# A change to a kernel

A Trainium2 kernel in raw Bass. Each change is traced through the code before it is run; then its result is given, and at the end why.

## The inputs

From the reference program:

~~~python
D_MODEL = 1024
BATCH = 1
SEQ = 512
DEPTH = 1
CHUNK = 64
N_LEFT_CHUNKS = 8
BAND = (N_LEFT_CHUNKS + 1) * CHUNK
A_HEADS = 8
A_HEAD_DIM = 64
A_WIDTH = A_HEADS * A_HEAD_DIM
REL_CLIP = 256
B_HEADS = 8
B_HEAD_DIM = 64
B_WIDTH = B_HEADS * B_HEAD_DIM
IDX_HEADS = 8
IDX_DIM = 32
TOPK_MAX = 256
Q_BLOCK = 128
ROPE_THETA = 500000.0
ROT_DIM_B = B_HEAD_DIM // 4
ROT_DIM_IDX = IDX_DIM // 4
EPS = 1e-6
NEG = -1e30
SPLIT_SIZES = (
    A_WIDTH, A_WIDTH, A_WIDTH, A_WIDTH,
    B_WIDTH, B_HEAD_DIM, B_HEAD_DIM, B_WIDTH,
    IDX_HEADS * IDX_DIM, IDX_DIM, IDX_HEADS,
    D_MODEL, D_MODEL,
)
IN_WIDTH = sum(SPLIT_SIZES)
DEPTH_2 = 2
N_MIXERS = 2
N_A_LAYERS = (DEPTH_2 + 1) // 2
N_B_LAYERS = DEPTH_2 // 2
HG_HEADS = 6
HG_KDIM = 128
HG_VDIM = 128
HG_CHUNK = 64
HG_F = HG_HEADS * HG_KDIM
HG_V = HG_HEADS * HG_VDIM
MLA_HEADS = 6
MLA_Q_LORA = 384
MLA_KV_LORA = 256
MLA_NOPE = 128
MLA_ROPE = 64
MLA_QK = MLA_NOPE + MLA_ROPE
MLA_VDIM = 128
ROPE_THETA_2 = 10000.0
MIX_W = 768
def setup_inputs(seed=0):
    out = dict(first_inputs(seed))
    for name, value in second_inputs(seed + 1).items():
        if name != "x":
            out[name + "_2"] = value
    return out
def setup_inputs(seed=0):
    import zlib
    import numpy as np
    out = dict(_drawn_inputs(seed))
    spreads = {}
    factors = {'norm_gain': 3.452,
     'b_merge': 8.0,
     'rel_bias': 5.569,
     'mix_norm_g_2': 3.402,
     'ffn_norm_g_2': 2.84,
     'mem_norm_g_2': 8.0,
     'mem_q_norm_g_2': 8.0,
     'mem_k_norm_g_2': 8.0,
     'conv_b_2': 2.913,
     'hg_lb_logits_2': 2.902,
     'hg_out_norm_g_2': 4.622,
     'mla_qa_norm_g_2': 8.0,
     'mla_kva_norm_g_2': 8.0,
     'mla_q_norm_g_2': 8.0,
     'mla_k_norm_g_2': 8.0}
    for name, (base, spread) in spreads.items():
        noise = np.random.default_rng([zlib.crc32(name.encode()), seed]).standard_normal(out[name].shape)
        drawn = base * np.exp(spread * noise) if base else spread * noise
        out[name] = __import__('jax').numpy.asarray(drawn.astype(out[name].dtype))
    for name, factor in factors.items():
        out[name] = (out[name] * factor).astype(out[name].dtype)
    return out
~~~

## The kernel

This version passes the check below. Parts that the changes do not touch are left out, as marked.

~~~python
import itertools
from contextlib import ExitStack
import numpy as np
import concourse.bass as bass
from concourse import mybir
F32 = mybir.dt.float32
F32R = mybir.dt.float32r
I32 = mybir.dt.int32
I8 = mybir.dt.int8
ALU = mybir.AluOpType
ACT = mybir.ActivationFunctionType
P = 128
TOK = 512
# ... lines 14 to 22 left out
DH = 64
# ... lines 24 to 33 left out
SLAB = 1024
COLS = {}
def _col(name, n):
    COLS[name] = (sum(c for _, c in COLS.values()), n)
# ... lines 38 to 44 stand in the diff
class Job:
    def __init__(self, slabs, banks, kts, empties):
        self.slabs, self.banks, self.kts, self.empties = slabs, banks, kts, empties
        self.done = slabs[-1] + 1
    def bank(self, t=0):
        return PLACE[self.banks[t]]
def plan_stream():
    jobs, emptied, place, before, n, u, at_ = {}, [], [], [], 0, 0, 0
    count = {"act": 0, "dve": 0}
    latest = {}
    def add(name, nslab, nbank, kts, who, among=(0, 1, 2, 3)):
        nonlocal n, u, at_
        jobs[name] = Job(list(range(n, n + nslab)), list(range(u, u + nbank)), kts, who)
        n += nslab
        for _ in range(nbank):
            count[who] += 1
            emptied.append((who, count[who]))
            b = among[at_ % len(among)]
            at_ = at_ % len(among) + 1
# ... lines 64 to 77 left out
    at_ = 0
    for k in range(KD):
        add(f"za{k}", 1, 1, KD, "act", (2, 4))
    at_ = 0
# ... lines 82 to 99 left out
    at_ = 0
# ... lines 101 to 104 left out
    at_ = 0
# ... lines 106 to 114 left out
    assert at_ % 4 == 0
# ... lines 116 to 129 left out
    at_ = 0
    add("uv1", 1, NT, 2, "act", (4, 3, 0, 1))
    at_ = 0
# ... lines 133 to 156 left out
HEADS, GROUPS = plan_heads()
# ... lines 158 to 174 left out
def build(nc, stream, xt_in, memt_in, pars, convp, consts, rope_tabs, toep, masks8, resets, cz_in, pos_in, out):
    with ExitStack() as ctx:
        BASE = 16512
        KB = 1024
        def at(name, shape, kb, dt=F32):
            return nc.alloc_sbuf_tensor_at(name, shape, dt, offset=BASE + int(kb * KB))
        def bank(name):
            return ctx.enter_context(nc.psum_tensor(name, [P, TOK], F32))
        def sem(name):
            return ctx.enter_context(nc.semaphore(name))
# ... lines 185 to 190 left out
        CONST = at("CONST", [P, 7, P], 80)
        IDENT, ONES, BONES, ROTB, ROTI, ROTM, CHB = (CONST[:, i, :] for i in range(7))
# ... lines 193 to 201 left out
        TMP = at("TMP", [P, 2, TOK], 110)
        ST = at("ST", [P, 32], 114)
        NR = at("NR", [P, NT, 1], 114.25)
        HR = at("HR", [P, 2, 24, 1], 114.375)
        KS = at("KS", [P, 1, NT], 114.625)
        MX8 = at("MX8", [P, 8], 114.75)
        A0 = 115
# ... lines 209 to 222 left out
        VB = at("VB", [P, NT, DH], A0 + 64)
# ... lines 224 to 242 left out
        HB = at("HB", [P, HG, TOK], A0 + 0)
# ... lines 244 to 248 left out
        MSK = at("MSK", [P, 7 * DH + P], A0 + 72, I8)
        MSKI = at("MSKI", [P, 7 * DH + P], A0 + 76, I32)
# ... lines 251 to 261 left out
        QR = at("QR", [P, 3, TOK], A0 + 32)
# ... lines 263 to 267 left out
        ANG = at("ANG", [P, 3, TOK], A0 + 0)
        RQM = at("RQM", [P, 16], 114.6875)
        MS = at("MS", [P, 48], 114.8125)
        VAR, EPSV, VKV2, ROOTS, IVAR, EPSQ, EPSM, VSCALE = (MS[:, a:b] for a, b in (
            (0, 4), (4, 8), (8, 16), (16, 24), (24, 28), (28, 32), (32, 36), (36, 40)))
        CKH = at("CKH", [P, 2, TOK], A0 + 72, F32R)
        CKL = at("CKL", [P, 2, TOK], A0 + 76, F32R)
# ... lines 275 to 280 stand in the diff
        def keys_and_queries(h, m):
            return bass.AP(tensor=HKQ[:, h, :].tensor, offset=TOK * h,
                           ap=[[2 * HG * TOK, P], [2 * m, TOK // (2 * m)], [HG * TOK + m, 2], [1, m]])
        DBS = ctx.enter_context(nc.psum_tensor("DB", [P, 4, TOK], F32))
        SC = [bank(f"SC{i}") for i in range(2)]
        TB = bank("TB")
        OB = bank("OB")
        DB = [DBS[:, i, :] for i in range(4)] + [TB[:, :]]
        RB = [TB, OB]
        RH = [RS, SB[:, 1, :]]
        LOGIT = (SC[0], SC[1], TB, OB)
        RELU = (SB[:, 0, :], SB[:, 1, :], PB[:, 0, :], PB[:, 1, :])
        SUMS_AT = {"mk": (SC[0], 0), "qm0": (SC[0], 16), "hoa": (TB, 16), "hob": (TB, 32), "hoc": (TB, 40),
                   "qm1": (OB, 12), "qn": (SC[0], 28), "kn": (SC[0], 52)}
# ... lines 295 to 306 left out
        def col(name, i=0):
            c = COLS[name][0] + i
            return PAR[:, c:c + 1]
# ... lines 310 to 343 left out
        lat_ss = sem("lat_ss")
# ... lines 345 to 355 left out
        root_sq = sem("root_sq")
        sum_made = sem("sum_made")
        x_back = sem("x_back")
# ... lines 359 to 364 stand in the diff
        iacc_done = sem("iacc_done")
        qk_done = sem("qk_done")
        bm_done = sem("bm_done")
# ... lines 368 to 378 left out
        hs_sq = sem("hs_sq")
# ... lines 380 to 398 left out
        sin_done = sem("sin_done")
        sin_neg = sem("sin_neg")
        dve_chain = sem("dve_chain")
        act_chain = sem("act_chain")
        arena_free = sem("arena_free")
        gain_done = sem("gain_done")
# ... lines 405 to 423 left out
        def steps_a():
            for p in range(4):
                for i in range(NT):
                    for e in range(2):
                        r = slice(DH * e, DH * e + DH)
                        w = P * (i + 1)
                        h = 2 * p + e
                        yield dict(qk=[(QA[r, p, P * i:P * i + P], KA[r, p, 0:w])], w=w,
                                   bias=TP[:, p % 2, e, TOK - w:TOK],
                                   v=[VA[:, s, DH * h:DH * h + DH] for s in range(i + 1)],
                                   bank=OUT2[p % 2], o=OUT2[p % 2][r, P * i:P * i + P], first=(i == 0 and e == 0), last=(i == NT - 1 and e == 1),
                                   kind="a", grp=p)
        def steps_b():
            for p in range(4):
                for i in range(NT):
                    for e in range(2):
                        r = slice(DH * e, DH * e + DH)
# ... lines 441 to 590 left out
        def _(pe):
            mm = nc.tensor.matmul
# ... lines 593 to 644 left out
            def token_tiles(name, hi, lo, n, tiles=NT, xready=None):
                job = JOBS[name]
                per = job.kts // len(job.slabs)
                for j, sl in enumerate(job.slabs):
                    s = sl % SPLIT
                    for kk in range(per):
# ... lines 651 to 657 left out
                        for t in range(tiles):
# ... lines 659 to 662 left out
                            mm(o, hi(k)[:, ts], WH[:, s, c], start=(k == 0), stop=False)
                            mm(o, lo(k)[:, ts], WH[:, s, c], start=False, stop=False)
                            last = mm(o, hi(k)[:, ts], WL[:, s, c], start=False, stop=(k == job.kts - 1))
# ... lines 666 to 672 left out
            def sum_cols(o, sq, mat, start=True, stop=True, step=None):
                m, nt = mat.shape[-1], sq.shape[-1] // P
                for t in range(nt):
                    c = t * (step or m)
                    last = mm(o[:, c:c + m], sq[:, P * t:P * t + P], mat, start=start and t == 0,
                              stop=stop and t == nt - 1)
                return last
            def spread(o, src):
                for t in range(src.shape[-1] // P):
                    last = nc.tensor.transpose(o[:, P * t:P * t + P], src[:, P * t:P * t + P], IDENT)
                return last
            def norm_sum(q, n=TOK):
                pe.wait_ge(acc_done, ACC[q] + (KD - 1 if q in SQB else 1))
                if q == 3:
                    sum_cols(SC[0][:, 4:8], TMP[:, 1, 0:n], ONES[:, 0:1]).then_inc(ss_done, 1)
                else:
                    sum_cols(SC[0], PB[:, 0 if q in SQB else 2, 0:n], ONES[:, 0:1]).then_inc(ss_done, 1)
            def norm_spread(q, n=TOK):
                pe.wait_ge(rs_ready, rooted(q) + 1)
                if q == 3:
                    spread(OB, TMP[:, 0, 0:n]).then_inc(rs_spread, 1)
                else:
                    spread(SC[1], RS[:, 0:n]).then_inc(rs_spread, 1)
            def attention(seg, banks_read, beside=None, pieces=lambda k: 2 * (k >= 2), third=(), turned=()):
# ... lines 697 to 699 left out
                for k in range(n + 3):
                    if k < n:
# ... lines 702 to 708 left out
                        for a in range(len(pair[0]["qk"])):
                            for s in pair:
                                if s["kind"] == "m1" and s is pair[1]:
                                    pe.wait_ge(qk_done, s["g"])
                                last = mm(s["score"][:, 0:s["w"]], *s["qk"][a], start=(a == 0), stop=(a == len(s["qk"]) - 1))
                                if a == len(s["qk"]) - 1:
                                    last.then_inc(qk_done, 1)
                    for _ in range(pieces(k) if beside is not None else 0):
                        next(beside, None)
                    if k >= 3:
# ... lines 719 to 724 left out
                        for t in range(nv):
                            for e, s in enumerate(pair):
                                last = mm(s["o"], s["v"][t], pt[:, e, P * t:P * t + P], start=(t == 0), stop=(t == nv - 1))
                        last.then_inc(pv_done, 1)
                    if 2 <= k < n + 2:
# ... lines 730 to 733 left out
                        for wait in turned if k == 2 else ():
# ... lines 735 to 737 left out
                            for t in range(s["w"] // P):
                                last = nc.tensor.transpose(tb[:, e, P * t:P * t + P], PROB[s["g"] % 4][:, P * t:P * t + P], IDENT)
                        last.then_inc(tr_done, 1)
# ... lines 741 to 748 stand in the diff
                q0, names, m, nt = GROUPS[group]
                bank_, c0 = SUMS_AT[group]
                idxs = HEADS[names[a]][1]
                c = c0 + m * nt * a
                o, idx = bank_[:, c:c + m * nt], idxs[part]
                mat = BONES[:, 0:P:DH] if m == 2 else ONES[:, 0:1]
                sq = (TMP[:, int(names[a][2]) % 2, :] if group[:2] == "ho" else square_at(idx))[:, 0:P * nt]
                pe.wait_ge(hs_sq, idx + 1)
                if group == "qn":
                    o = bank_[:, c0 + 8 * (a // 2) + (a % 2) * (part == 0):c0 + 8 * (a // 2) + 8]
                    mat = BONES[:, 0:P:DH] if part else mat
                    sum_cols(o, sq, mat, part == 1 and a == 0, part == 0 and a == MLH - 1, 2).then_inc(hs_ss, 1)
                else:
                    sum_cols(o, sq, mat, part == 0, part == len(idxs) - 1).then_inc(hs_ss, 1)
            def head_spread(name, bank_=None):
                q = spread_of(name)
                pe.wait_ge(hs_bc, q + 1)
                if name[:2] == "kn":
                    pe.wait_ge(*((gain_done, 1) if name in ("kn0", "kn1") else (hs_done, HEADS[name][0] - 1)))
                group = name[:2] if name[:2] in GROUPS else name[:3] if name[:3] in GROUPS else name
                n = TOK if group[:2] == "ho" else P * GROUPS[group][3]
                src = HB[:, int(name[2]), :] if group[:2] == "ho" else RH[q % 2]
                if group == "mk":
                    c = slice(MEM * (q % 2), MEM * (q % 2) + MEM)
                    bank_, src = (SC[1], OB)[q // 2][:, c], RH[q // 2][:, c]
                spread(bank_ if bank_ is not None else (SC[1], OB)[q % 2], src[:, 0:n]).then_inc(hs_rb, 1)
            pe.wait_ge(zeros_set, 1)
            for _ in range(5):
                mm(OB[:, :], PT[:, 0, 0:P], PT[:, 0, :], start=True, stop=True)
# ... lines 778 to 781 left out
            pe.wait_ge(*emptied("vbiw"))
# ... lines 783 to 789 left out
            rotate(0, ROTI, IQ[:, 0, :], emptied("iq0"))
            rotate(1, ROTI, IQ[:, 1, :], emptied("iq1"))
            feature_job("qa0", xh, xl)
            rotate(2, ROTI, IK[:, :], emptied("ikb"))
            rotate(3, ROTB, KBT[:, :], emptied("ikb"))
# ... lines 795 to 797 left out
            pe.wait_ge(roped, 4)
            for i in range(1, NT):
                for four in range(IDXH // 4):
                    if n:
                        pe.wait_ge(irelu_done, n)
                    for h in range(4):
                        r = slice(IDXD * h, IDXD * h + IDXD)
                        mm(LOGIT[h][:, 0:P * (i + 1)], IQ[r, four, P * i:P * i + P], IK[r, 0:P * (i + 1)],
# ... lines 806 to 809 left out
            for g in ("qb", "ga", "gb"):
                for k in range(4):
                    feature_job(f"{g}{k}", xh, xl)
                    turned = {("ga", 2): 0, ("ga", 3): 1, ("gb", 0): 2, ("gb", 1): 3}.get((g, k))
                    if turned is not None:
                        rotate(4 + turned, ROTB, QB[:, turned, :], emptied(f"qb{turned}"))
            pe.wait_ge(irelu_done, n)
            pe.wait_ge(*emptied("ka3", dve_emptied))
            pe.wait_ge(*emptied("va"))
            gates = itertools.chain(*(feature_tiles(k, xh, xl) for k in [f"za{k}" for k in range(KD)] + ["zb0"]))
            attention(segments["ab"], [], gates, lambda k: 2 if k < 32 else 1, turned=[emptied("gb3"), (roped, 8)])
# ... lines 821 to 912 left out
            def output_spread(a):
                pe.wait_ge(*((ho_out, 4), (ho_out, 5), emptied("hg4", dve_emptied), (lv_cp, 59), (lv_cp, 60), (ho_out, 6))[a])
# ... lines 915 to 920 left out
            for h in range(HG):
                tiles = GATE_AT.get(h, [1, 2, 3, 4, 5, 7, 7, 8])
                for l in range(10):
                    if l:
                        level(h, l)
                    if h and l == 6:
                        if h == 1:
                            pe.wait_ge(*emptied("hg0", dve_emptied))
# ... lines 929 to 962 left out
            def tail(l, hi, lo, ni, inputs, jobs=range(KD)):
                for k in jobs:
                    feature_job(f"wo{l}{k}", hi, lo, inputs=inputs if k == 0 else None)
                feature_job(f"ua{l}_0", xh, xl, inputs=lambda j: emptied(f"wo{l}{j}", dve_emptied))
# ... lines 967 to 975 left out
                with pe.Fori(1, FF // 2) as it:
                    for j in range(4):
# ... lines 978 to 980 left out
                        for k in range(KD):
                            c = slice(P * k, P * k + P)
                            o = DB[j][:, :]
                            mm(o, WH[:, s, c], xh(k), start=(k == 0), stop=False)
                            mm(o, WH[:, s, c], xl(k), start=False, stop=False)
                            last = mm(o, WL[:, s, c], xh(k), start=False, stop=(k == KD - 1))
# ... lines 987 to 990 left out
                with pe.Fori(0, KD // 4) as it:
                    for j in range(4):
                        pe.wait_ge(dve_emptied, it * 4 + (d0 + j))
                        o = DB[j][:, :]
                        for k in range(FF):
# ... lines 996 to 1001 left out
                            mm(o, WH[:, s, c], GH[:, k, :], start=(k == 0), stop=False)
                            mm(o, WH[:, s, c], GL[:, k, :], start=False, stop=False)
                            last = mm(o, WL[:, s, c], GH[:, k, :], start=False, stop=(k == FF - 1))
# ... lines 1005 to 1009 left out
            feature_job("ckv0", xh, xl, inputs=lambda j: emptied(f"dn0{j}", dve_emptied))
# ... lines 1011 to 1016 left out
            pe.wait_ge(kpe_sq, 1)
            sum_cols(SC[0][:, 76:80], PB[:, 2, :], BONES[:, 0:1]).then_inc(kpe_ss, 1)
            for k in range(1, 3):
# ... lines 1020 to 1027 stand in the diff
            cq, ckv = (lambda j: CQH[:, j, :], lambda j: CQL[:, j, :]), (lambda j: CKH[:, j, :], lambda j: CKL[:, j, :])
            pe.wait_ge(*emptied("ckv1", dve_emptied))
            packed_job("ukn0", [ckv] * 4)
            pe.wait_ge(lat_acc, 2)
# ... lines 1032 to 1038 stand in the diff
            pe.wait_ge(*emptied("cq2", dve_emptied))
            packed_job("uqr0", [cq] * 2)
            key_sums(4, 5)
# ... lines 1042 to 1060 stand in the diff
            pe.drain().then_inc(arena_free, 1)
            for k in range(2, 4):
                head_sum("qn", k)
            for k in range(4, 6):
                head_spread(f"kn{k}")
            token_job("uv0", *ckv, 384)
            for k in range(4, 6):
                head_sum("qn", k)
            values = token_tiles("uv1", *ckv, 384)
            next(values)
            pe.wait_ge(roped, 12)
# ... lines 1072 to 1078 left out
            attention(segments["lm"], [emptied("uv0")], itertools.chain(values, output),
                      lambda k: 1 if k == 0 else 2 * (k > n), [(qn_sum, 1), (hs_done, HEADS["kn5"][0] + 1)], [emptied("uv1")])
# ... lines 1081 to 1084 left out
        def _(act):
            A = nc.scalar.activation
            split_next = [0]
            def high(n, turn=0, turns=0):
                if n >= SPLIT:
                    act.wait_ge(slab_used, turn * turns + (n - SPLIT + 1))
                act.wait_ge(raw_in[n % RING], turn * (16 * turns // RING) + 16 * (n // RING + 1))
# ... lines 1092 to 1103 left out
            def evac(name, dst, func=ACT.Copy, t=0, width=TOK, **kw):
                job_ready(name)
                A(dst, DB[JOBS[name].bank(t)][:, 0:width], func, **kw).then_inc(act_emptied, 1)
            def norm_squares(ni, src, ready, n=TOK, tiles=range(KD)):
                for k in tiles:
                    ready(k)
                    if k >= 3:
                        act.wait_ge(acc_done, ACC[ni] + k - 2)
                    A(SQ[:, k % 2, 0:n] if k else PB[:, 0, 0:n], src(k), ACT.Square).then_inc(sq_done, 1)
            def norm_std(ni, n=TOK):
# ... lines 1114 to 1116 left out
                if ni == 3:
                    act.wait_ge(root_sq, 1)
                    A(ST[:, 12:16], ST[:, 4:8], ACT.Sqrt, scale=1.0 / D, bias=col("eps")).then_inc(std_done, 1)
                    return
                A(NR[:, 0:n // P, 0], SC[0][:, 0:n // P], ACT.Sqrt, scale=1.0 / D, bias=col("eps")).then_inc(std_done, 1)
            def late_tile(k, dk, b, gain, final=None):
                act.wait_ge(sum_made, k + 1)
                A(flat(XH[:, dk, :]), DB[b][:, :], ACT.Identity, scale=gain)
                A(SQ[:, b % 2, :], DB[b][:, :], ACT.Square)
                if final is not None:
                    A(PB[:, b % 2, :], DB[b][:, :], ACT.Square, scale=final)
                    A(flat(X[:, dk, :]), DB[b][:, :], ACT.Identity, scale=final).then_inc(x_back, 1)
                    return
                A(flat(X[:, dk, :]), DB[b][:, :], ACT.Copy).then_inc(x_back, 1)
            def head_square(idx, src, n=TOK):
# ... lines 1132 to 1137 left out
                A(square_at(idx)[:, 0:n], src, ACT.Square).then_inc(hs_sq, 1)
            def group_std(group, scale, eps):
# ... lines 1140 to 1145 left out
                A(HR[:, g % 2, 0:n, 0], bank_[:, c:c + n], ACT.Sqrt, scale=scale,
                  bias=col("eps", eps)).then_inc(hs_std, len(names))
# ... lines 1148 to 1185 left out
            for k in range(KD):
                act.wait_ge(x_in[k], 16)
                A(XH[:, k, :], X[:, k, :], ACT.Identity, scale=col("norm_gain", k)).then_inc(xh_done, 1)
# ... lines 1189 to 1199 left out
            turned = TB[:, :].rearrange("p (t n) -> p t n", n=P)
# ... lines 1201 to 1228 left out
            act.wait_ge(roped, 4)
# ... lines 1230 to 1235 left out
            for t in range(NT):
                A(VA[:, t, :], DB[JOBS["va"].bank(t)][:, :], ACT.Identity, scale=NR[:, t, :]).then_inc(act_emptied, 1)
# ... lines 1238 to 1249 left out
            def next_bias(s):
                done, at_ = divmod(s["g"] // 2 - 5, 4)
# ... lines 1252 to 1274 left out
            for k in range(KD):
                for a in range(3 * k, min(3 * k + 3, 2 * KD)):
                    l, j = a // KD, a % KD
                    A(MXH[:, j, MEM * l:MEM * l + MEM], memory(j), ACT.Identity, scale=col(f"mem{l}", j)).then_inc(xh_done, 1)
# ... lines 1279 to 1310 left out
            for k in range(HG):
# ... lines 1312 to 1318 left out
                A(HK[:, k, :], b[:, :], ACT.Sigmoid, scale=-1.0).then_inc(act_emptied, 1)
            for k in range(HG):
                act.wait_ge(act_emptied, EMPTIED[JOBS[f"hf{k}"].banks[0]][1])
                A(HB[:, k, :], HB[:, k, :], ACT.Ln, scale=LBC[:, 30 + k:31 + k], bias=LBC[:, 24 + k:25 + k]).then_inc(hf_ln, 1)
# ... lines 1323 to 1330 left out
            def values(k, tiles=range(NT)):
                for t in tiles:
                    A(HV[:, t, 384 * k:384 * k + 384], DB[JOBS[f"hv{k}"].bank(t)][:, 0:384], ACT.Identity,
                      scale=ST[:, 24 + t:25 + t]).then_inc(act_emptied, 1)
# ... lines 1335 to 1363 left out
            def square(use, src):
                if use >= 2:
                    act.wait_ge(hs_ss, HEADS[f"ho{use - 2}"][1][0] + 1)
                A(TMP[:, use % 2, :], src, ACT.Square).then_inc(hs_sq, 1)
# ... lines 1368 to 1370 left out
            def gate_tanh(h):
                act.wait_ge(rscaled, 2 * HG + h + 1)
                A(HGT[:, h, :], DB[JOBS[f"hg{h}"].bank()], ACT.Tanh, scale=0.5).then_inc(hg_tanh, 1)
# ... lines 1374 to 1408 left out
            def tail(l, ni):
                for k in range(KD):
                    split_past(f"wo{l}{k}")
                    late_tile(LATE[ni] + k, k, JOBS[f"wo{l}{k}"].bank(), col(f"ffn{l}", k))
# ... lines 1413 to 1415 left out
                with act.Fori(0, FF // 2) as it:
                    for jj in range(2):
                        for e, dst in ((0, SB), (1, PB)):
# ... lines 1419 to 1424 left out
                            A(dst[:, jj, :], DB[j][:, :], ACT.Identity, scale=w[:, 4 * e + 2:4 * e + 3],
# ... lines 1426 to 1439 left out
            def latent_high(name, hi, gain, sq):
                job_ready(name)
                A(hi, DB[JOBS[name].bank()], ACT.Identity, scale=gain)
                A(sq, DB[JOBS[name].bank()], ACT.Square).then_inc(lat_sq, 1)
            def evacuated(name, t=0):
                act.wait_ge(act_emptied, EMPTIED[JOBS[name].banks[t]][1])
            act.wait_ge(acc_done, ACC[5] + 1)
            for k in range(2):
                latent_high(f"ckv{k}", CKH[:, k, :], col("kva", k), SQ[:, k, :])
            job_ready("kpe")
            act.wait_ge(ss_done, 6)
# ... lines 1451 to 1457 stand in the diff
            act.wait_ge(kv_var, 1)
            A(ROOTS, VKV2, ACT.Sqrt).then_inc(kv_std, 1)
            act.wait_ge(lat_acc, 1)
            latent_high("cq2", CQH[:, 2, :], col("qa", 2), SQ[:, 1, :])
            for h in range(4):
                evac("ukn0", KN[:, h, :], t=h)
            evacuated("ukn0", 3)
            for h in range(4):
                head_square(HEADS[f"kn{h}"][1][0], KN[:, h, :])
            for h in range(4, 6):
                evac("ukn1", KN[:, h, :], t=h - 4)
            evacuated("ukn1", 1)
            evac("qm10", QM1[:, 0, :])
            for h in range(4, 6):
                head_square(HEADS[f"kn{h}"][1][0], KN[:, h, :])
            evac("qm11", QM1[:, 1, :])
# ... lines 1474 to 1479 stand in the diff
                    act.wait_ge(hs_rb, q - 1)
                    A(RH[q % 2].rearrange("p (t n) -> p t n", n=P) if q % 2 else RS[:, :].rearrange("p (t n) -> p t n", n=P),
                      HR[:, GROUPS["kn"][0] % 2, NT * h:NT * h + NT, :].broadcast_to([P, NT, P]), ACT.Copy).then_inc(hs_bc, 1)
            for k in range(3):
                job_ready(f"uqr{k // 2}")
# ... lines 1485 to 1490 stand in the diff
            act.wait_ge(qm_sum, 2)
            A(RQM[:, :], RQM[:, :], ACT.Sqrt).then_inc(hs_std, MLH + 2)
            act.wait_ge(kn_root, 1)
            act.wait_ge(kv_spread, 1)
            key_factors(0, 1)
            for k in range(3):
                for t in range(2):
                    evac(f"uqn{k}", QN[:, 2 * k + t, :], t=t)
                evacuated(f"uqn{k}", 1)
                for h in (2 * k, 2 * k + 1):
                    head_square(HEADS[f"qn{h}"][1][0], QN[:, h, :])
# ... lines 1502 to 1504 left out
            def head_values(k):
                act.wait_ge(slab_used, JOBS[f"uv{k}"].done)
                for t in range(NT):
                    A(MV[:, t, 384 * k:384 * k + 384], DB[JOBS[f"uv{k}"].bank(t)][:, 0:384], ACT.Identity,
                      scale=VSCALE[:, t:t + 1]).then_inc(act_emptied, 1)
            head_values(0)
            split_past("uv0")
            qn = HR[:, GROUPS["qn"][0] % 2, 0:24, 0]
            act.wait_ge(qn_sum, 1)
            A(qn, qn, ACT.Sqrt).then_inc(hs_std, MLH)
            def last_values(s):
                if s is segments["lm"][0][1]:
                    head_values(1)
                if s is segments["lm"][2][1]:
# ... lines 1519 to 1522 left out
        def _(dve):
            V = nc.vector
            chain = [0]
            def link(ins):
                chain[0] += 1
                ins.then_inc(dve_chain, 1)
                dve.wait_ge(dve_chain, chain[0])
# ... lines 1530 to 1545 left out
            def first_out(name, dst, scale=1.0):
                dve.wait_ge(slab_used, JOBS[name].done)
                V.scalar_tensor_tensor(dst, DB[JOBS[name].bank()], scale, ROOT0[:, :], ALU.mult, ALU.mult).then_inc(dve_emptied, 1)
            def split_out(hi, lo, src, signal=None):
                link(V.tensor_copy(hi, src))
                last = V.tensor_tensor(lo, src, hi.bitcast(F32), ALU.subtract)
                if signal is None:
# ... lines 1553 to 1563 stand in the diff
                dve.wait_ge(x_back, k + 1)
                V.scalar_tensor_tensor(flat(XL[:, dk, :]), DB[b], gain, flat(XH[:, dk, :]).bitcast(F32), ALU.mult, ALU.subtract
                                       ).then_inc(dve_emptied, 1)
# ... lines 1567 to 1576 left out
            def head_copy(group, a, dst):
# ... lines 1578 to 1580 left out
                V.tensor_copy(dst[:, 0:P * nt].rearrange("p (t n) -> p t n", n=P // m),
# ... lines 1582 to 1588 left out
            def group_out(s):
                dve.wait_ge(pv_done, s["g"] // 2 + 1)
                p, src = s["grp"], s["bank"][:, :]
                if s["kind"] in "ab":
                    gate, hi, lo = (GA, YAH, YAL) if s["kind"] == "a" else (GB, YBH, YBL)
                    t = p
                    link(V.tensor_tensor(TMP[:, 0, :], src, gate[:, p, :], ALU.mult))
                    src = TMP[:, 0, :]
# ... lines 1597 to 1599 left out
                else:
                    t = p + 6 * (s["kind"] == "m1")
                    dve.wait_ge(o_high, LATENT_OUT[t] - 10)
                    V.tensor_tensor(YL1[:, t, :], src, YH1[:, t, :].bitcast(F32), ALU.subtract).then_inc(o_out, 1)
                    return
                link(V.tensor_copy(hi[:, t, :], src))
                yield
                low = YLM[:, p, :] if s["kind"] == "m0" else lo[:, t, :]
                V.tensor_tensor(low, src, hi[:, t, :].bitcast(F32), ALU.subtract).then_inc(o_out, 1)
                if src is not s["bank"]:
                    dve.wait_ge(o_out, s["group"] + 1)
            def attention(seg, beside=None, keep=False, between=None):
# ... lines 1612 to 1621 left out
                for k in range(n + 4):
                    for _ in range(4 if beside is not None and k >= 2 else 0):
# ... lines 1624 to 1626 left out
                    if k < n:
                        for s in seg[k]:
# ... lines 1629 to 1635 left out
                            last = V.tensor_tensor_reduce(out=SHIFT[g % 4][:, 0:s["w"]], in0=s["score"][:, 0:s["w"]], in1=s["bias"],
                                                          scale=-1.0, scalar=3.0e38, op0=ALU.add, op1=ALU.min, accum_out=least)
# ... lines 1638 to 1641 left out
                            V.scalar_tensor_tensor(least, least, -1.0, s["both"], ALU.mult, ALU.mult).then_inc(bm_done, 2)
# ... lines 1643 to 1687 left out
            link(V.tensor_tensor(GAINQK, col("qn"), col("kn"), ALU.mult))
# ... lines 1689 to 1746 left out
            for k in range(KD):
# ... lines 1748 to 1751 left out
                V.tensor_tensor(TMP[:, 0, :], DB[j.bank()][:, :], ZA[:, k, :], ALU.mult).then_inc(dve_emptied, 1)
                dve.wait_ge(act_emptied, EMPTIED[JOBS[f"zb{k}"].banks[0]][1])
                V.tensor_tensor(TMP[:, 1, :], DB[j.bank(1)][:, :], SQ[:, k % 2, :], ALU.mult).then_inc(dve_emptied, 1)
# ... lines 1755 to 1784 left out
            V.tensor_copy(TMP[:, 1, :], OB[:, :]).then_inc(acc_done, 1)
# ... lines 1786 to 1799 left out
            for src, dst in ((24, RS), (20, TMP[:, 0, :])):
                V.tensor_copy(dst[:, 0:TOK].rearrange("p (t n) -> p t n", n=P),
                              ST[:, src:src + 4].rearrange("p (t o) -> p t o", o=1).broadcast_to([P, NT, P])).then_inc(rs_ready, 1)
# ... lines 1803 to 1895 left out
            def place(h, l):
# ... lines 1897 to 1905 left out
                if l < 7:
                    m = LEVELS[l]
                    V.copy_predicated(PT[:, h % 2, :].rearrange("p (t n s m) -> p t n s m", t=NT, s=2, m=m)[:, :, :, 1, :],
                                      MSK[:, DH * l:DH * l + DH].rearrange("p (t n m) -> p t n m", t=1, m=m
                                                                           ).broadcast_to([P, NT, DH // m, m]),
                                      s[:, 0:DH * NT].rearrange("p (t n m) -> p t n m", t=NT, m=m)).then_inc(lv_cp, 1)
# ... lines 1912 to 1968 left out
            def tail(l, ni, gain):
# ... lines 1970 to 1984 left out
                with dve.Fori(0, FF // 2) as it:
                    for jj in range(2):
# ... lines 1987 to 2001 left out
                        V.tensor_tensor(TMP[:, jj, :], PT[:, jj, :], PB[:, jj, :], ALU.mult).then_inc(cv_g, 1)
# ... lines 2003 to 2005 left out
                        V.tensor_copy(gh, TMP[:, jj, :]).then_inc(dve_chain, 1)
                        dve.wait_ge(dve_chain, it * 6 + (c0 + 3 * jj + 3))
                        V.tensor_tensor(gl, TMP[:, jj, :], gh.bitcast(F32), ALU.subtract).then_inc(g_done, 1)
# ... lines 2009 to 2029 left out
            def angle(i):
                dst, quarter = ANG[:, 2 * i, :], 0.25 * i
                link(V.tensor_scalar(turns, ang, float(1 / (2 * np.pi)), quarter, ALU.mult, ALU.add))
                link(V.tensor_scalar(turns, turns, ROUND, ROUND, ALU.add, ALU.subtract))
                link(V.scalar_tensor_tensor(dst, turns, -TURN[0], ang, ALU.mult, ALU.add))
                link(V.scalar_tensor_tensor(dst, turns, -TURN[1], dst, ALU.mult, ALU.add))
                link(V.scalar_tensor_tensor(dst, turns, -TURN[2], dst, ALU.mult, ALU.add))
                link(V.tensor_scalar(dst, dst, float(2 * np.pi * quarter), HALFTURN, ALU.add, ALU.min))
                V.tensor_scalar(dst, dst, -HALFTURN, None, ALU.max).then_inc(ang_done, 1)
# ... lines 2039 to 2041 left out
            link(V.tensor_scalar(EPSM, VAR, DH * EPS, None, ALU.mult))
            link(V.reciprocal(IVAR, VAR))
            latent_low("ckv0", CKL[:, 0, :], CKH[:, 0, :], col("kva", 0), 1)
            turns, ang = ANG[:, 1, :], PT[:, 1, :]
            dve.wait_ge(pos_ready, 16)
            link(V.tensor_copy(PT[:, 0, :], POSI[:, :]))
            link(V.tensor_scalar(ang, PT[:, 0, :], col("inv"), None, ALU.mult))
            angle(0)
            latent_low("ckv1", CKL[:, 1, :], CKH[:, 1, :], col("kva", 1), 2)
# ... lines 2051 to 2053 left out
            V.tensor_scalar(KPR[:, :], DB[JOBS["kpe"].bank()], col("kn", 1), None, ALU.mult).then_inc(dve_emptied, 1)
# ... lines 2055 to 2057 left out
            latent_low("cq0", CQL[:, 0, :], CQH[:, 0, :], col("qa", 0), 3)
# ... lines 2059 to 2062 left out
            latent_low("cq1", CQL[:, 1, :], CQH[:, 1, :], col("qa", 1), 4)
# ... lines 2064 to 2068 left out
            latent_low("cq2", CQL[:, 2, :], CQH[:, 2, :], col("qa", 2), 5)
# ... lines 2070 to 2072 left out
            link(V.tensor_scalar(EPSQ, EPSQ, 192 * EPS, None, ALU.mult))
            dve.wait_ge(kv_spread, 1)
            dve.wait_ge(dve_emptied, EMPTIED[JOBS["kpe"].banks[0]][1])
# ... lines 2076 to 2082 stand in the diff
            V.tensor_tensor(kn.rearrange("p (h t) -> p h t", t=NT), SC[0][:, c:c + 24].rearrange("p (h t) -> p h t", t=NT),
                            KS[:, :, :].broadcast_to([P, MLH, NT]), ALU.add).then_inc(kn_sum, 1)
# ... lines 2085 to 2099 stand in the diff
            qn, c = HR[:, GROUPS["qn"][0] % 2, 0:24, 0], SUMS_AT["qn"][1]
            V.tensor_tensor(qn.rearrange("p (k t e) -> p k t e", k=3, e=2),
                            SC[0][:, c:c + 24].rearrange("p (k t e) -> p k t e", k=3, e=2),
                            EPSQ.rearrange("p (k t e) -> p k t e", k=1, e=1).broadcast_to([P, 3, NT, 2]), ALU.add
                            ).then_inc(qn_sum, 1)
            dve.wait_ge(hs_std, HEADS["qn5"][0] + 1)
            link(V.reciprocal(qn, qn))
            link(V.tensor_scalar(qn, qn, -1.0, None, ALU.mult))
            attention(segments["lm"])
            tail(1, 6, "ffn1")
def host_layout(inputs):
# ... lines 2111 to 2115 left out
    stream = np.zeros((NSLAB, P, SLAB), np.float32)
# ... lines 2117 to 2134 left out
    feature("vbiw", np.concatenate([vb, iw, np.zeros((D, P - DH - IDXH), np.float32)], 1))
    feature("iq0", c(iq, 0))
    feature("iq1", c(iq, 1))
    feature("ikb", np.concatenate([kb, ik, np.zeros((D, P - DH - IDXD), np.float32)], 1))
# ... lines 2139 to 2173 left out
    uqr = [uq[:, 2 * k:2 * k + 2, P:].reshape(384, P) for k in range(3)]
    for k in range(3):
        packed(f"uqn{k}", [uq[:, h, :P] for h in (2 * k, 2 * k + 1)])
    packed("uqr0", uqr[:2])
    packed("uqr1", uqr[2:])
# ... lines 2179 to 2182 left out
    def cols(v):
        return v.reshape(-1, P).T
    inv_m = (np.float32(10000.0) ** (-np.arange(32, dtype=np.float32) / np.float32(32))).astype(np.float32)
    pars = np.zeros((P, NCOL), np.float32)
    qn, kn = f["mla_q_norm_g_2"][0], f["mla_k_norm_g_2"][0]
    for name, v in (("norm_gain", cols(f["norm_gain"][0])), ("final_gain", cols(f["final_norm_gain"])),
                    ("mix0", cols(f["mix_norm_g_2"][0])), ("mix1", cols(f["mix_norm_g_2"][1])),
                    ("ffn0", cols(f["ffn_norm_g_2"][0])), ("ffn1", cols(f["ffn_norm_g_2"][1])),
                    ("mem0", cols(f["mem_norm_g_2"][0])), ("mem1", cols(f["mem_norm_g_2"][1])),
                    ("bm0", cols(f["b_merge"][0, 0])), ("bm1", cols(f["b_merge"][0, 1])),
                    ("mq0", cols(np.tile(f["mem_q_norm_g_2"][0], 2))), ("mq1", cols(np.tile(f["mem_q_norm_g_2"][1], 2))),
                    ("mk0", cols(np.tile(f["mem_k_norm_g_2"][0], 2))), ("mk1", cols(np.tile(f["mem_k_norm_g_2"][1], 2))),
                    ("lb", cols(f["hg_lb_logits_2"])), ("onorm", cols(f["hg_out_norm_g_2"][0])),
                    ("qa", cols(f["mla_qa_norm_g_2"][0])), ("kva", cols(f["mla_kva_norm_g_2"][0])),
# ... lines 2197 to 2202 stand in the diff
    for l in range(2):
        for half in range(2):
            for tap in range(3):
                convp[:, l, :, 4 * half + tap] = cols(f["conv_w_2"][l, tap, 2816 * half:2816 * half + 2816])
            convp[:, l, :, 4 * half + 3] = cols(f["conv_b_2"][l, 2816 * half:2816 * half + 2816])
    def rotation(head, rot):
        m, half = np.zeros((P, P), np.float32), rot // 2
# ... lines 2210 to 2215 left out
    chb = np.where((part < CHUNK) & (free >= CHUNK), np.float32(NEG), np.float32(0))
    consts = np.stack([np.eye(P, dtype=np.float32), np.ones((P, P), np.float32),
                       (part // DH == free // DH).astype(np.float32), rotation(DH, 16), rotation(IDXD, 8),
                       rotation(DH, 64), chb], 1).astype(np.float32)
    def rope_table(head, rot):
        half = rot // 2
        inv = (np.float32(500000.0) ** (-np.arange(half, dtype=np.float32) / np.float32(half))).astype(np.float32)
        ang = (np.arange(TOK, dtype=np.float32)[None, :] * inv[:, None]).astype(np.float64)
        c_, s_ = np.ones((P, TOK), np.float32), np.zeros((P, TOK), np.float32)
        for b in range(0, P, head):
            for a in range(2):
                c_[b + half * a:b + half * a + half] = np.cos(ang)
                s_[b + half * a:b + half * a + half] = np.sin(ang)
        return c_, s_
    rope_tabs = np.stack([*rope_table(IDXD, 8), *rope_table(DH, 16)])
    c_ = np.arange(TOK)[None, :]
    at_ = 256 + np.minimum(part - c_ + TOK - P, 256)
    toep = f["rel_bias"][0][:, at_].reshape(4, 2, P, TOK).transpose(0, 2, 1, 3).copy()
# ... lines 2234 to 2237 left out
    resets = np.tile((np.arange(TOK) % P != 0).astype(np.float32), (P, 1))
    cz = np.where(c_ - (TOK - P) <= part, np.float32(0), np.float32(NEG)).astype(np.float32)
    xt = np.ascontiguousarray(f["x"][0].T).reshape(KD, P, TOK)
    memt = np.ascontiguousarray(f["mem_2"][0].T.reshape(KD, P, MEM).transpose(1, 0, 2))
    return dict(stream=stream, xt=xt, memt=memt, pars=pars, convp=convp, consts=consts, rope=rope_tabs,
# ... lines 2243 to 2257 left out
~~~

## The check

Each version is built for the chip and then run in the instruction-level simulator with its race detector on. The run must end, and the outputs must be finite and agree with the reference within bounds. A version can fail by a data race, a semaphore race, a deadlock, NaN or inf, wrong values, a read of memory that it has not written, or a refusal by the build. The simulator fills memory that was never written with NaN and refuses most reads of bytes that still belong to an earlier tile.

## Change 1, to the kernel above

~~~diff
--- before.py
+++ after.py
@@ -38,7 +38,7 @@
 for _name, _n in (("norm_gain", KD), ("final_gain", KD), ("mix0", KD), ("mix1", KD), ("ffn0", KD),
                   ("ffn1", KD), ("mem0", KD), ("mem1", KD), ("bm0", KD), ("bm1", KD), ("mq0", 1),
                   ("mq1", 1), ("mk0", 1), ("mk1", 1), ("lb", 3 * HG), ("onorm", 1), ("qa", 3),
-                  ("kva", 2), ("qn", 2), ("kn", 2), ("inv", 1), ("eps", 3)):
+                  ("kva", 2), ("qn", 2), ("kn", 2), ("inv", 1), ("turn", 1), ("eps", 3)):
     _col(_name, _n)
 NCOL = sum(c for _, c in COLS.values())
 GATE_BANK = [4, 1, 0, 1, 0, 1]
@@ -275,6 +275,8 @@
         COSM = at("COSM", [P, TOK], A0 + 80)
         SINM = at("SINM", [P, TOK], A0 + 82)
         POSI = at("POSI", [P, TOK], A0 + 84, I32)
+        KPRT = at("KPRT", [P, TOK], A0 + 62)
+        QRT = at("QRT", [P, 3, TOK], A0 + 64)
         KPR = at("KPR", [P, TOK], A0 + 60)
         YLM = at("YLM", [P, 2, TOK], A0 + 68, F32R)
         HALF = [slice(0, DH), slice(DH, P)]
@@ -359,6 +361,8 @@
         squared = sem("squared")
         scaled = sem("scaled")
         rot_done = sem("rot_done")
+        kp_turned = sem("kp_turned")
+        qr_turned = sem("qr_turned")
         roped = sem("roped")
         ilog_done = sem("ilog_done")
         irelu_done = sem("irelu_done")
@@ -741,8 +745,8 @@
             def rotate(r, mat, src, ready):
                 pe.wait_ge(*ready)
                 if r >= 2:
-                    pe.wait_ge(roped, r - 1 if r < 8 else r)
-                mm(RB[r % 2 if r < 8 else 0][:, :], mat, src, start=True, stop=True).then_inc(rot_done, 1)
+                    pe.wait_ge(roped, r - 1)
+                mm(RB[r % 2][:, :], mat, src, start=True, stop=True).then_inc(rot_done, 1)
             def emptied(name, by=act_emptied):
                 return by, EMPTIED[JOBS[name].banks[-1]][1]
             def head_sum(group, a, part=0):
@@ -1020,8 +1024,6 @@
                 feature_job(f"cq{k}", xh, xl)
             pe.wait_ge(kv_bc, 1)
             spread(SC[1], RS[:, :]).then_inc(kv_spread, 1)
-            def turn(k):
-                rotate(9 + k, ROTM, QR[:, k, :], emptied(f"uqr{k // 2}"))
             def key_sums(*heads):
                 for h in heads:
                     head_sum("kn", h)
@@ -1032,7 +1034,6 @@
             sum_cols(OB[:, 8:12], PB[:, 0, :], ONES[:, 0:1]).then_inc(lat_ss, 1)
             packed_job("ukn1", [ckv] * 2)
             feature_job("qm10", xh, xl)
-            rotate(8, ROTM, KPR[:, :], (gain_done, 1))
             key_sums(0, 1)
             feature_job("qm11", xh, xl)
             key_sums(2, 3)
@@ -1042,19 +1043,16 @@
             packed_job("uqr1", [cq])
             for k in range(2):
                 head_sum("qm1", k)
-            turn(0)
             packed_job("uqn0", [cq] * 2)
             pe.wait_ge(kn_sum, 1)
             for k in range(3):
                 head_sum("qn", 2 * k, 1)
-            turn(1)
             pe.wait_ge(qm_sum, 2)
             for k in range(2):
                 head_spread(f"kn{k}")
             packed_job("uqn1", [cq] * 2)
             for k in range(2):
                 head_sum("qn", k)
-            turn(2)
             for k in range(2, 4):
                 head_spread(f"kn{k}")
             packed_job("uqn2", [cq] * 2)
@@ -1451,7 +1449,7 @@
             A(PB[:, 2, :], DB[JOBS["kpe"].bank()], ACT.Square).then_inc(kpe_sq, 1)
             for k, t in enumerate((SINM, COSM)):
                 act.wait_ge(ang_done, k + 1)
-                A(t[:, :], ANG[:, 2 * k, :], ACT.Sin).then_inc(sin_done, 1)
+                A(t[:, :], ANG[:, 2 * k, :], ACT.Sin, scale=1.0 if k else col("turn")).then_inc(sin_done, 1)
             act.wait_ge(sin_done, 2)
             for k in range(2):
                 latent_high(f"cq{k}", CQH[:, k, :], col("qa", k), PB[:, k, :])
@@ -1474,6 +1472,10 @@
             evacuated("qm11")
             for k in range(2):
                 head_square(HEADS[f"qm1{k}"][1][0], QM1[:, k, :])
+            def turn_halves(dst, src, signal):
+                for h in range(P // DH):
+                    for to, at_ in ((DH * h, DH * h + 32), (DH * h + 32, DH * h)):
+                        act.dma_start(dst[to:to + 32], src[at_:at_ + 32]).then_inc(signal, 16)
             def key_factors(*heads):
                 for h in heads:
                     q = spread_of(f"kn{h}")
@@ -1485,6 +1487,11 @@
                 b = DB[JOBS[f"uqr{k // 2}"].bank(k % 2)]
                 head_square(HEADS[f"qn{2 * k}"][1][1], b[:, :])
                 A(QR[:, k, :], b[:, :], ACT.Identity, scale=col("qn", 1)).then_inc(act_emptied, 1)
+                if k == 0:
+                    act.wait_ge(gain_done, 1)
+                    turn_halves(KPRT, KPR, kp_turned)
+            evacuated("uqr1")
+            turn_halves(QRT, QR, qr_turned)
             kn = HR[:, GROUPS["kn"][0] % 2, 0:24, 0]
             act.wait_ge(kn_sum, 1)
             A(kn, kn, ACT.Sqrt, scale=1.0 / 192).then_inc(kn_std, 1)
@@ -1553,11 +1560,11 @@
                     link(last)
                 else:
                     last.then_inc(signal, 1)
-            def rope(r, x, cos, sin):
-                dve.wait_ge(rot_done, r + 1)
+            def rope(r, x, cos, sin, turned=None, ready=None):
+                dve.wait_ge(*(ready or (rot_done, r + 1)))
                 if r:
                     dve.wait_ge(roped, r)
-                link(V.tensor_tensor(TMP[:, 0, :], RB[r % 2 if r < 8 else 0][:, :], sin, ALU.mult))
+                link(V.tensor_tensor(TMP[:, 0, :], RB[r % 2][:, :] if turned is None else turned, sin, ALU.mult))
                 link(V.tensor_tensor(x, x, cos, ALU.mult))
                 V.tensor_tensor(x, x, TMP[:, 0, :], ALU.add).then_inc(roped, 1)
             def late_low(k, dk, b, gain, sums=((SC[1], SQ),)):
@@ -2076,7 +2083,7 @@
             V.tensor_tensor(KPR[:, :], KPR[:, :], SC[1][:, :], ALU.mult).then_inc(gain_done, 1)
             dve.wait_ge(sin_done, 2)
             dve.wait_ge(gain_done, 1)
-            rope(8, KPR[:, :], COSM[:, :], SINM[:, :])
+            rope(8, KPR[:, :], COSM[:, :], SINM[:, :], KPRT[:, :], (kp_turned, 16 * 4))
             dve.wait_ge(roped, 9)
             dve.wait_ge(hs_ss, HEADS["kn5"][1][0] + 1)
             kn, c = HR[:, GROUPS["kn"][0] % 2, 0:24, 0], SUMS_AT["kn"][1]
@@ -2085,15 +2092,15 @@
             query_sums("qm1")
             dve.wait_ge(kn_std, 1)
             V.reciprocal(kn, kn).then_inc(kn_root, 1)
-            rope(9, QR[:, 0, :], COSM[:, :], SINM[:, :])
+            rope(9, QR[:, 0, :], COSM[:, :], SINM[:, :], QRT[:, 0, :], (qr_turned, 16 * 4))
             def keys(*heads):
                 for h in heads:
                     r, half = head_root(f"kn{h}"), HALF[h % 2]
                     link(V.scalar_tensor_tensor(KN[:, h, :], KN[:, h, :], GAINQK, r, ALU.mult, ALU.mult))
                     V.tensor_tensor(KR[half, h // 2, :], KPR[half, :], r[half], ALU.mult).then_inc(hs_done, 1)
-            rope(10, QR[:, 1, :], COSM[:, :], SINM[:, :])
+            rope(10, QR[:, 1, :], COSM[:, :], SINM[:, :], QRT[:, 1, :], (qr_turned, 16 * 4))
             keys(0, 1)
-            rope(11, QR[:, 2, :], COSM[:, :], SINM[:, :])
+            rope(11, QR[:, 2, :], COSM[:, :], SINM[:, :], QRT[:, 2, :], (qr_turned, 16 * 4))
             keys(2, 3, 4, 5)
             query_roots("qm1")
             dve.wait_ge(hs_ss, max(HEADS[f"qn{h}"][1][0] for h in range(MLH)) + 1)
@@ -2197,6 +2204,7 @@
                     ("qn", cols(np.concatenate([qn[:P], qn[P:], qn[P:]]))),
                     ("kn", cols(np.concatenate([kn[:P], kn[P:], kn[P:]]))),
                     ("inv", cols(np.tile(inv_m, 4))),
+                    ("turn", cols(np.tile(np.repeat(np.array([-1, 1], np.float32), 32), 2))),
                     ("eps", np.tile(np.array([EPS, DH * EPS, 192 * EPS], np.float32), (P, 1)))):
         pars[:, COLS[name][0]:COLS[name][0] + COLS[name][1]] = v
     convp = np.zeros((P, 2, FF, 8), np.float32)
~~~

### Trace

**Step 1. Hunks in order.**
- COLS gains `("turn", 1)` before `eps`, so NCOL grows by one and `eps` moves up one column.
- `KPRT` [P,512] goes at A0+62 and `QRT` [P,3,512] at A0+64.
- Semaphores `kp_turned` and `qr_turned` are added.
- PE `rotate` loses its r >= 8 cases; `turn`, `rotate(8, ...)` and `turn(0..2)` go, with their waits on `gain_done`, `roped` and `emptied("uqr..")` and their writes to TB.
- ACT: the SINM `Sin` gets `scale=col("turn")`.
- ACT: `turn_halves` issues four DMAs per call; one call follows QR[:,0], one follows `evacuated("uqr1")`.
- DVE: `rope` takes `turned` and `ready`; ropes 8 to 11 read KPRT or QRT.
- Host: the `turn` column holds -1 for 32 rows and +1 for 32 rows, twice.

**Step 2. Column count.** The old sum is 10·8 + 4 + 18 + 1 + 3 + 2 + 2 + 2 + 1 + 3 = 116 columns, 464 bytes; now 117, 468 bytes. The line that places PAR is left out. The host fills `pars` by COLS, sized NCOL, and `col("eps", i)` goes through COLS, so the shift is consistent. `cols` on 128 values gives (128, 1), which fits.

**Step 3. Does the arithmetic equal the removed rotation?** A 64-row head with rotation 64 needs out[0:32] = -x[32:64] and out[32:64] = x[0:32]. The loop for h=0 gives (to, at_) = (0, 32) and (32, 0); for h=1 it gives (64, 96) and (96, 64). All 128 rows are written once. The sign enters through sin(-a) = -sin(a) on rows 0..31 and 64..95. The angle is clamped by `ALU.min` HALFTURN and `ALU.max` -HALFTURN, so negating it stays in range. k=0 in `enumerate((SINM, COSM))` is SINM, reading ANG[:,0] with quarter 0, the sine; `1.0 if k` leaves COSM alone. The printed uses of SINM are ropes 8 to 11. The lines building `rotation` are partly left out, but this sign is the standard one for half rotation. A [P,1] scale is legal for ACTIVATE, as the Trainium skill's ScalarE page says. Values agree.

**Step 4. Placement.** KPRT spans 62..64, QRT 64..70, KPR 60..62, CKH starts at 72. QRT overlaps VB (64) and YLM (68..72). YLM is written only for kind "m0" in `group_out`; the late segment "lm" uses "m1", which goes to YL1. VB belongs to the earlier "b" attention. Both are consumed before this phase: layer 0's output jobs and feed-forward precede `ckv0`. Other hidden tensors over 62..70 cannot be formed from the printed lines.

**Step 5. KPR to KPRT.** Writer: `V.tensor_tensor(KPR, KPR, SC[1], mult).then_inc(gain_done, 1)`. ACT waits `gain_done` 1, then issues four DMAs, each +16 on `kp_turned`. DVE's rope 8 waits 16·4 = 64, the full total, so no partial sum can meet it; the Trainium skill's DMA page says only the full count means all data landed. Only then does DVE read KPRT and overwrite KPR. Closed by `(kp_turned, 16 * 4)`.

**Step 6. QR to QRT.** ACT writes QR[:,0], QR[:,1], QR[:,2], each with +1 on `act_emptied`. Is issue on ACT enough before a DMA from ACT? It is not relied on: `evacuated("uqr1")` waits the count of the last of the three. Four DMAs of [32,3,512] give 64; ropes 9, 10 and 11 all wait 64. Rope 9's in-place write of QR[:,0] follows all reads. Rows are contiguous and sides match in shape and dtype. Partition moves are in dim 0, which a DMA may do.

**Step 7. Deadlock: rope 8 now waits on ACT at uqr k=0.** DVE blocks at rope 8 until ACT has `job_ready("uqr0")`, a head square, the QR write and `gain_done`. `gain_done` is earlier in DVE's own queue, needing `kv_spread`, which PE issues right after the cq jobs. Does PE's uqr0 need DVE work after rope 8? In the old version DVE, right after rope 8, waited `hs_ss` for kn5, from `key_sums(4, 5)`, which follows uqr0 on PE. So uqr0 already needed nothing from later DVE. `packed_job("uqr0")` waits `emptied("cq2", dve_emptied)`, before `gain_done`. If the hidden lines of `head_square` wait for earlier sums (kn or qm1), PE reaches them without later DVE work: the first such wait is `kn_sum`, after uqr1 and the qm1 sums. No cycle is seen.

**Step 8. Ropes 9 to 11.** `qr_turned` is issued by ACT before its `kn_sum` wait. ACT's k=1 and k=2 need uqr0 and uqr1, which PE runs before `kn_sum`. DVE then gives `kn_sum`, waits `kn_std`, gives `kn_root`, enters rope 9 with 64 coming. ACT needs `qm_sum` and `kn_root`, both before rope 9. PE's `pe.wait_ge(roped, 12)` still gets its twelfth increment. The queue advances.

**Step 9. Orders that removed PE waits gave.** `rotate(8)` held PE at `gain_done` before `key_sums(0, 1)`.
- SC[1], read by the gain product: first rewritten by the kn0 spread, and `head_spread` waits `gain_done` for kn0 and kn1 itself.
- SC[0], columns 52..76, beside kpe sums 76..80 that DVE presumably reads for KS: PE still waits `lat_acc` 2, whose increment lies in left-out lines near cq2; the KS line is hidden.
- OB: lat sums at 8:12 are read somewhere for EPSQ, before `gain_done`. The next PE writes to OB are qm1 sums at 12:28, after uqr1. Their printed wait is `hs_sq`, from ACT squares issued before ACT's `gain_done` wait. Thus a same-bank access at disjoint columns loses its printed order. Bytes do not meet, and ukn1, qm10, qm11, uqr0 and uqr1 lie between, so the accesses are far apart in time. Overwriting 8:12 itself waits on kn1's `gain_done`. This remains a small doubt because the reading line is hidden.
- TB: nothing of r >= 8 writes or reads it, so uv1's use is freer.

**Step 10. TMP and other neighbours.** Rope still writes TMP[:,0] after `roped, r`, with links intact. QR's readers in "lm" attention wait `roped` 12. `rot_done` is used only for r < 8 now, with counts 1 to 8 matching. `head_spread` for kn2 onward waits `hs_done`, produced after rope 10.

**Step 11. Weighing.** No certain fault was found. The riskiest new access is the DMA read of QR followed by DVE's in-place rope, closed by `(qr_turned, 16 * 4)` with `evacuated("uqr1")`. Remaining doubts are the OB bank order, which would show as a data race, and hidden tensors under 62..70. The forecast is a pass.

Verdict before the run: it passes the check (chance of passing: 77 in 100).

### Result

The version failed with a data race.

~~~text
PsumBankConflict: PSUM bank conflict (core 0): PE WRITE(OB) and the earlier DVE READ(OB) both use PSUM bank 7, partitions 0-31, and nothing orders them: the earlier instruction is DVE instruction #1204 and engine PE is only synchronized with DVE instructions through #1203.
Prior Instruction I-11655 : DVE TensorScalarPtr wait:S[lat_ss]>=2 out=[dt.float32@MS_134_set+28:[[48, 128], [1, 4]]] in=[dt.float32@OB_set+8:[[512, 128], [1, 4]], 0.0026041666666666665, dt.float32@MS_134_set+4:[[48, 128], [1, 4]]] op0=AluOpType.mult reverse0=False op1=AluOpType.add reverse1=False apply_transpose=False is_tensor_scalar_addr=False is_scalar_tensor_tensor=True is_tensor_tensor_scan=False negate_second_output=False  update:S[dve_chain]++1
Current Instruction I-5639 :  PE Matmult wait:S[hs_sq]>=19 out=[dt.float32@OB_set+12:[[512, 128], [1, 2]]] in=[dt.float32@CONST_55_set+256:[[896, 128], [64, 2]], dt.float32@PB_61_set:[[1536, 128], [1, 128]]] start_tensor_calc=True stop_tensor_calc=False tile_size=(128, 128) tile_position=(0, 0) 
~~~

## Trying a fix

Step 9 found it: `Matmult` I-5639 is the first qm1 sum, at `OB+12`, waiting only `hs_sq>=19`; DVE #1204 reads `OB+8` into EPSQ (`MS+28`), while PE knows DVE through #1203. Removing `rotate(8, ...)` dropped PE's `gain_done` wait; restoring it there regains every order it gave.

~~~diff
--- before.py
+++ after.py
@@ -1035,4 +1035,5 @@
             packed_job("ukn1", [ckv] * 2)
             feature_job("qm10", xh, xl)
+            pe.wait_ge(gain_done, 1)
             key_sums(0, 1)
             feature_job("qm11", xh, xl)
~~~

The EPSQ read is linked through `dve_chain` ahead of the product that raises `gain_done`, so PE's qm1 sums now follow it. The wait stood at this place before the change, and DVE needs only `kv_spread` and earlier work there, so no cycle arises. The removed rotations and their writes to TB stay out. What remains is a second fault: hidden tensors under KPRT and QRT, or an order lost with the waits on `roped`. A pass is likelier than not. Chance of passing: 82 in 100.

The patched version passed the check.

The run confirms that the restored wait closes the bank conflict and that, with that wait in place, nothing else in the change fails the check; the patched version was not run on a chip. The patch cures the fault and keeps all of the change. It adds more order than the reported pair needs: from `key_sums(0, 1)` on, PE is held for `gain_done`. The same wait after `packed_job("uqr1", [cq])`, ahead of the `head_sum("qm1", k)` loop, would order this pair too.

## Why change 1 failed

The deciding rule is in the Trainium skill's PSUM page: two engines may not use one bank and quadrant at once, whatever the columns. Before the change, `rotate(8, ROTM, KPR[:, :], (gain_done, 1))` kept PE behind DVE's read of the latent sums.

A chip would be harmed if the two overlapped: the error is `PSUM_COLLISION`, with wrong data in colliding reads. How likely the overlap is was not measured.

The trace in hindsight. Step 9 found the very pair and then let it go: "Thus a same-bank access at disjoint columns loses its printed order." It took disjoint bytes and intervening PE jobs for safety. Neither orders two engines, and a different address in the same bank and quadrant still collides. The printed code showed the exposure, though the DVE read itself stands in a left-out line: `SUMS_AT["qm1"]` is `(OB, 12)` and the latent sums go to `OB[:, 8:12]`. The removed call's other wait, on `roped` 8, had already been made by the "ab" attention, so it was no loss. Step 11 then kept the pair only as a doubt and forecast a pass.

Step 9's SC[0] doubt and step 4's overlap doubt concern lines left out. The patched version keeps both placements and passed; its restored wait stands ahead of the key sums into SC[0], so its run does not test that doubt without the wait.

To carry over. When a removed block carried a cross-engine wait, list each PSUM bank and 32-partition quadrant that the waiting engine reads or writes afterwards, and check that some remaining wait orders it after every other engine's earlier accesses to the same bank and quadrant; disjoint columns or distance in the queue do not count.
